# A change to a kernel

A Trainium2 kernel in Tile. Each change is traced through the code before it is run; then its result is given, and at the end why.

## The inputs

From the reference program:

~~~python
D_MODEL = 1024
BATCH = 1
SEQ = 256
DEPTH = 1
MEM_LEN = 256
D_CONV = D_MODEL
CONV_KERNEL = 31
D_SHORT = D_MODEL
SHORT_KERNEL = 3
D_POOL = D_MODEL
POOL_WINDOWS = (2, 4, 8, 16)
N_POOL_GROUPS = 4
POOL_GROUP = D_POOL // N_POOL_GROUPS
N_BRANCHES = 3
D_IN_PROJ = 2 * D_CONV + 3 * D_SHORT + D_POOL + N_BRANCHES * D_MODEL
N_XHEADS = 4
XHEAD_DIM = D_MODEL // N_XHEADS
N_EXPERTS = 32
TOP_K = 4
D_EXPERT = D_MODEL
SWIGLU_LIMIT = 7.0
SWIGLU_ALPHA = 1.702
EXPERT_BLOCK = 128
DEEPNORM_ALPHA = float((2 * DEPTH) ** 0.25)
DEEPNORM_BETA = float((8 * DEPTH) ** -0.25)
LN_EPS = 1e-5
DEPTH_2 = 2
HEAD_DIM = 64
N_SB_HEADS = 8
N_MOBA_HEADS = 8
N_ATT_HEADS = N_SB_HEADS + N_MOBA_HEADS
ATT_W = N_ATT_HEADS * HEAD_DIM
SB_QBLOCK = 128
MOBA_BLOCK = 256
MOBA_TOPK = 3
MOBA_QBLOCK = 32
N_RET_HEADS = 4
RET_DK = D_MODEL // N_RET_HEADS
RET_DV = 2 * RET_DK
RET_QK_W = N_RET_HEADS * RET_DK
RET_V_W = N_RET_HEADS * RET_DV
RET_CHUNK = 128
D_FF = -(-8 * D_MODEL // 768) * 256
def setup_inputs(seed=0):
    out = dict(first_inputs(seed))
    for name, value in second_inputs(seed + 1).items():
        if name != "x":
            out[name + "_2"] = value
    return out
def setup_inputs(seed=0):
    import zlib
    import numpy as np
    out = dict(_drawn_inputs(seed))
    spreads = {}
    factors = {'mem_ln_g': 4.962,
     'mem_ln_b': 2.891,
     'ln_a_b': 4.214,
     'b_a_out': 3.791,
     'b_gu': 8.0,
     'b_down': 8.0,
     'ret_gn_2': 2.883}
    for name, (base, spread) in spreads.items():
        noise = np.random.default_rng([zlib.crc32(name.encode()), seed]).standard_normal(out[name].shape)
        drawn = base * np.exp(spread * noise) if base else spread * noise
        out[name] = __import__('jax').numpy.asarray(drawn.astype(out[name].dtype))
    for name, factor in factors.items():
        out[name] = (out[name] * factor).astype(out[name].dtype)
    return out
~~~

## The kernel

This version passes the check below. Parts that the changes do not touch are left out, as marked.

~~~python
import math
from collections import deque
from contextlib import ExitStack
import numpy as np
import concourse.bass as bass
import concourse.tile as tile
from concourse import mybir
from concourse._compat import with_exitstack
F32 = mybir.dt.float32
F32R = mybir.dt.float32r
I32 = mybir.dt.int32
AF = mybir.ActivationFunctionType
# ... lines 13 to 15 left out
D = 1024
T = 256
NCH = 8
NE = 32
CAP = 64
DFF = 2816
NFF = DFF // 128
# ... lines 23 to 29 stand in the diff
QP = ()
HB = 3
PJ = (2, 2, 2, 3, 4, 4)
FIRST = 0
QKV = [('k', 0), ('q', 0), ('v', 0), ('k', 1), ('q', 1), ('v', 1)]
NB = 3
TP = 7
UTAP = 4
AHD = (0, 0, 0, 2)
AZ = 4
LAG = ((1, 1), (1, 1))
# ... lines 41 to 60 stand in the diff
    ("mem_ln_g", 8), ("mem_ln_b", 8), ("b_in", 72), ("conv_a_w", 31 * 8), ("conv_a_b", 8),
    ("ln_a_g", 8), ("ln_a_b", 8), ("b_a_out", 8), ("conv_b_w", 24), ("pool_scale", 8),
    ("ln1_g", 8), ("ln1_b", 8), ("ln2_g", 8), ("ln2_b", 8), ("ln3_g", 8), ("ln3_b", 8),
    ("ada_b_2", 96), ("norm_gains_2", 32), ("ret_gn_2", 16), ("final_norm_2", 8), ("c_2", 8),
# ... lines 65 to 74 left out
def _pack(slices):
    n = len(slices)
    while len(slices) % 16:
        slices.append(slices[-1])
# ... lines 79 to 90 left out
def host_layout(inp):
    A = {k: np.asarray(v) for k, v in inp.items()}
# ... lines 93 to 98 left out
    for n, w in VECS:
        v = A[n]
        if n == "conv_a_w":
# ... lines 102 to 109 left out
    sec = {"a1": 0, "a2": 1, "gb": 2, "gc": 3, "v": 4, "pool": 5, "ga": 6, "gb_": 7, "gc_": 8}
    def wi(s, j):
        return _slices(win, slice(sec[s] * 1024 + j * 256, sec[s] * 1024 + j * 256 + 256))
    sl = []
# ... lines 114 to 122 stand in the diff
        sl += wi("gc_", j)
    for j in range(4):
        sl += wi("gb_", j) + _slices(A["w_b_out"][0], _blk(j))
    for j in range(4):
        sl += wi("ga", j)
    for n, js in (("w_xk", (0, 4)), ("w_xv", (0, 4)), ("w_a_out", (0, 4)), ("w_mix_out", (0, 4)), ("w_xq", (0, 4)), ("w_xo", (0, 4))):
        for j in range(*js):
            sl += _slices(A[n][0], _blk(j))
    r["wpre"], _ = _pack(sl)
    ada = A["ada_w_2"].transpose(1, 0, 2).reshape(1024, 12288)
    r["wadb"] = np.ascontiguousarray(ada.T.reshape(24, 4, 128, 1024).transpose(0, 2, 1, 3))
    r["cb"] = np.ascontiguousarray(np.broadcast_to(A["c_2"], (128, 1024)))
# ... lines 135 to 137 left out
    sl = []
    for n, half in QKV:
        for j in range(2):
            sl += _slices({"k": wk, "q": wq, "v": wv}[n], _blk(2 * half + j))
    for rows in ((slice(512, 1024), slice(0, 512)) if FIRST else (slice(0, 512), slice(512, 1024))):
        for j in range(4):
            sl += _slices(A["att_w_o_2"][0][rows], _blk(j))
# ... lines 145 to 152 left out
    sl += ffn(0)
    ri = A["ret_w_in_2"][0]
    for h in range(4):
        for j in range(2):
            sl += _slices(ri, _blk(16 + 2 * h + j))
        sl += _slices(ri, _blk(h)) + _slices(ri, _blk(4 + h))
        for j in range(2):
            sl += _slices(ri, _blk(8 + 2 * h + j))
    for rows in (slice(0, 1536), slice(1536, 2048)):
        for j in range(4):
            sl += _slices(A["ret_w_o_2"][0][rows], _blk(j))
    sl += ffn(1)
    r["wpost"], _ = _pack(sl)
    r["rw"] = np.ascontiguousarray(A["router_w"][0].reshape(8, 128, NE).transpose(1, 0, 2))
    r["rb"] = np.ascontiguousarray(np.broadcast_to(A["router_b"][0][None], (128, NE)))
    r["wgu"] = np.ascontiguousarray(A["w_gu"][0].reshape(NE // 2, 2, NCH, 128, 2 * D).transpose(0, 2, 3, 1, 4))
# ... lines 169 to 180 left out
    cst.append(np.broadcast_to(ci.reshape(1, 64), (128, 64)))
# ... lines 182 to 193 left out
    caus = np.where(k[:, None] >= q[None, :], 0.0, NEG)
# ... lines 195 to 199 left out
    for h in range(4):
        lg = np.log1p(-(2.0 ** (-5.0 - h)))
        d = q[None, :] - k[:, None]
        d0 = np.where(d >= 0, np.exp(lg * np.maximum(d, 0)), 0.0)
# ... lines 204 to 207 left out
INS = ["xT", "memT", "cols", "wpre", "wadb", "cb", "wpost", "rw", "rb", "wgu", "wdn", "bgu", "bdn", "cst", "cst2", "cst3", "cst4", "dec"]
class Weights:
    GR = 4
    def __init__(self, B, dram, share):
        self.B, self.dram, self.share = B, dram, share
        self.i = self.j = 0
        self.ready = deque()
        self.ins = ()
# ... lines 216 to 219 left out
    def load(self, g, parts=None):
        if parts is None and (g in self.raw or g >= self.dram.shape[0]):
# ... lines 222 to 228 left out
    def split(self, eng=None):
        g, s = divmod(self.j, 16)
        self.load(g)
        nc = self.B.nc
        src = self.raw[g][:, s:s + self.GR, :]
        if self.aside and self.j // self.GR in self.aside:
            eng = nc.gpsimd
        if self.j in self.place:
            wh, wl = self.place.pop(self.j)
        else:
            wh = self.B.wp.tile([128, self.GR, 256], F32R, tag="wh", name="wh")
            wl = self.B.wp.tile([128, self.GR, 256], F32R, tag="wl", name="wl")
        self.ins = (nc.scalar.activation(wh, src, AF.Copy).ins,
                    (eng or nc.vector).tensor_tensor(wl, src, wh.bitcast(F32), op=ALU.subtract).ins)
        self.ready.append((wh, wl))
        self.j += self.GR
        if s + self.GR == 16:
            del self.raw[g]
    def prefetch(self, n, eng=None):
        while self.j < self.i + n * self.GR:
            self.split(eng)
    def next(self):
        k = self.i % self.GR
        if k == 0:
            if self.i == self.j:
                self.split()
            self.cur = self.ready.popleft()
        self.i += 1
        return self.cur[0][:, k, :], self.cur[1][:, k, :]
# ... lines 258 to 260 left out
def program(ctx: ExitStack, tc: tile.TileContext, A, out, stop=None):
# ... lines 262 to 265 left out
    V, S, G, PE = nc.vector, nc.scalar, nc.gpsimd, nc.tensor
    cp = ctx.enter_context(tc.tile_pool(name="cp", bufs=1))
    B.raw = ctx.enter_context(tc.tile_pool(name="raw", bufs=RB))
    tp = ctx.enter_context(tc.tile_pool(name="tp", bufs=TP))
    ps = ctx.enter_context(tc.tile_pool(name="ps", bufs=4, space=PSUM))
    def tmp(shape=(128, 256), tag="t", dt=F32, bufs=None):
        return tp.tile(list(shape), dt, tag=tag, name="tmp_" + tag, bufs=bufs)
    def psum(shape, tag="mm", bufs=None):
        return ps.tile(list(shape), F32, tag=tag, name="ps_" + tag, bufs=bufs)
    X0 = cp.tile([128, NCH, T], F32, name="X0")
# ... lines 276 to 291 left out
    def col(name, c, w=1):
        return cols[:, COL[name] + c:COL[name] + c + w]
    S.activation(tmp((128, 1), tag="junk", bufs=2), eps5, AF.Sigmoid)
# ... lines 295 to 299 left out
    bg = deque()
    def paced():
        es = ExitStack()
        for i in (*wst.ins, *also):
            es.enter_context(tc.issue_after(i))
        return es
# ... lines 306 to 313 left out
    spare = [lambda: None]
    class Part:
        def __init__(self, st, XH, XL, width):
            self.st, self.XH, self.XL, self.width = st, XH, XL, width
            self.pts = [psum([128, width]) for _ in range(2)]
            self.k = 0
        def run(self, n):
            for k in range(self.k, self.k + n):
                wh, wl = self.st.next()
# ... lines 323 to 328 left out
    def product(st, XH, XL, kcs, evac, taps=0, width=T, mid={}, rest=None, ahead=0):
        spare[0]()
        pts = [psum([128, width]) for _ in range(2)]
        n = len(kcs)
        with ExitStack() as es:
            for i, kc in enumerate(kcs):
                wh, wl = st.next()
                if i in mid:
                    es.enter_context(tc.issue_after(mid[i]()))
# ... lines 338 to 349 left out
        if rest is None:
            out()
        else:
            rest.append(out)
        pump(taps % 2)
    def product_tok(st, XH, XL, kcs, evac, taps=0):
        spare[0]()
        pts = [psum([128, 256]) for _ in range(2)]
        n = len(kcs)
        for i, kc in enumerate(kcs):
            wh, wl = st.next()
# ... lines 361 to 373 left out
    def columns(H, L, *vs):
        for k, v in enumerate(vs):
            split(H[:, :, T + k], L[:, :, T + k], v)
    def scaled(H, L, c, x, g):
        i = S.activation(H[:, c, :T], x, AF.Copy, scale=g)
        V.scalar_tensor_tensor(L[:, c, :T], x, g, H[:, c, :T].bitcast(F32), op0=ALU.mult, op1=ALU.subtract)
        return i.ins
# ... lines 381 to 384 left out
    def split(dst_h, dst_l, src):
        return (S.activation(dst_h, src, AF.Copy).ins,
                V.tensor_tensor(dst_l, src, dst_h.bitcast(F32), op=ALU.subtract).ins)
    def behind(*ins):
        es = ExitStack()
        for i in ins:
            es.enter_context(tc.issue_after(i))
        return es
    def spread(dst, v, E):
        for t in range(2):
            d = tmp((128, 128))
            if E is S:
                i = S.activation(d, ident, AF.Copy, scale=v[:, t:t + 1])
            else:
                i = E.tensor_scalar(d, ident, v[:, t:t + 1], None, op0=ALU.mult)
            j = PE.matmul(dst[:, t * 128:t * 128 + 128], ones, d, start=True, stop=True)
        return j.ins
    class Stat:
        def __init__(self, center):
            self.center = center
            self.n = 0
            self.ins = None
            self.t = tp.tile([128, 2, T], F32, tag="stat", name="stat", bufs=2)
            self.late = []
        def add(self, r):
            n = self.n
            self.n += 1
            sq = self.t[:, 0, :]
            q = sq if n == 0 else tmp(tag="sq", bufs=2) if n > 5 else tmp()
            self.ins = S.activation(q, r, AF.Square).ins
            if n > 5:
                self.late.append((q, r))
            elif n == 0:
                if self.center:
                    G.tensor_copy(self.t[:, 1, :], r)
            else:
                if self.center:
                    G.tensor_tensor(self.t[:, 1, :], self.t[:, 1, :], r, op=ALU.add)
                G.tensor_tensor(sq, sq, q, op=ALU.add)
        def finish(self, eps, bank=False):
            self.sums()
            self.roots(eps, bank)
            return self.nm
        def sums(self):
            with behind(self.ins):
                S.activation(tmp((128, 1), tag="junk", bufs=2), eps5, AF.Sqrt)
            self.e = e = psum([128, 2, 2], tag="st", bufs=2)
            for i in range(1 + self.center):
                for t in range(2):
                    w = slice(128 * t, 128 * t + 128)
                    xs = [self.t[:, i, w]] + [x[i][:, w] for x in self.late]
                    for n, x in enumerate(xs):
                        i_ = PE.matmul(e[:, i, t:t + 1], x, mean[:, 0:1], start=(n == 0), stop=(n == 2))
            return i_.ins
        def roots(self, eps, bank=False):
            e = self.e
            rs = tmp((128, 2), tag="rs", bufs=2)
            mu = None
            if self.center:
                nm, m2 = tmp((128, 2), tag="nm", bufs=2), tmp((128, 2), tag="m2", bufs=2)
                V.tensor_scalar(nm, e[:, 1], -1.0, None, op0=ALU.mult)
                V.tensor_tensor(m2, nm, nm, op=ALU.mult)
                V.tensor_tensor(rs, e[:, 0], m2, op=ALU.subtract)
                S.activation(rs, rs, AF.Sqrt, bias=eps)
                if bank:
                    both = psum([128, 2, T], tag="st", bufs=2)
                    mu = both[:, 0]
                    spread(mu, nm, S)
                else:
                    b = psum([128, T], tag="st", bufs=2)
                    spread(b, nm, V)
                    mu = tmp(tag="mu", bufs=1)
                    S.activation(mu, b, AF.Copy)
            else:
                S.activation(rs, e[:, 0], AF.Sqrt, bias=eps)
            V.reciprocal(rs, rs)
            b = both[:, 1] if bank else psum([128, T], tag="st", bufs=2)
            i_ = spread(b, rs, S)
            self.nm = mu, b
            return i_
    line = []
    def normal(src, dst, H, L, c, nm, g, b, func=None, bank=False):
        mu, rs = nm
        x = src[:, c, :]
        if c == 0:
            line.clear()
# ... lines 471 to 477 stand in the diff
            y = psum([128, T], tag="tp", bufs=2)
            S.activation(y, t, func, bias=b)
            line.append(split(H[:, c, :], L[:, c, :], y)[1])
            return
        if H is not None:
            S.activation(H[:, c, :], t, AF.Identity, bias=b)
            line.append(V.scalar_tensor_tensor(L[:, c, :], t, b, H[:, c, :].bitcast(F32), op0=ALU.add, op1=ALU.subtract).ins)
        if dst is not None:
            if H is None and c % 2:
                S.activation(dst[:, c, :], t, AF.Identity, bias=b)
            else:
                G.tensor_scalar(dst[:, c, :], t, b, None, op0=ALU.add)
# ... lines 490 to 492 left out
    ADA = cp.tile([128, 96], F32, name="ADA")
    late = deque([*range(6), 8, 9, 6, 7, 10, 11, 14, 15, 12, 13, 16, 17, 20, 21, 18, 19, 22, 23])
    vec = [None, 0, 0]
# ... lines 496 to 510 stand in the diff
    def vector_ada(n=1):
        for _ in range(n):
            if vec[0] is None:
                if not coming:
                    ada_load()
                if not coming:
                    return
                vec[:] = [coming[0][0], 0, coming.popleft()[1]]
# ... lines 519 to 533 stand in the diff
    rwx = cp.tile([128, NCH, 33], F32, name="rwx")
    rc = cp.tile([128, 2, NE], F32, name="rc")
    gain_ = cp.tile([128, 4, 8], F32, name="gain_")
    sc = cp.tile([128, NCH, 4], F32, name="sc")
    kc = cp.tile([128, 4], F32, name="kc")
    k12 = cp.tile([128, 2, NCH], F32, name="k12")
    mod = ADA.rearrange("p (l s c) -> p l s c", l=2, s=6)
    def gain(n):
        l, i = divmod(n, 2)
        V.scalar_tensor_tensor(gain_[:, n], mod[:, l, 1 + 3 * i], 1.0, col("norm_gains_2", 8 * n, 8), op0=ALU.add, op1=ALU.mult)
    def norm_constants():
        g, b = col("ln3_g", 0, 8), col("ln3_b", 0, 8)
        G.memset(sc[:, :, 0], 1.0 / D)
        V.scalar_tensor_tensor(sc[:, :, 1], g, 1.0 / D, g, op0=ALU.mult, op1=ALU.mult)
        V.scalar_tensor_tensor(sc[:, :, 2], g, 1.0 / D, b, op0=ALU.mult, op1=ALU.mult)
        V.scalar_tensor_tensor(sc[:, :, 3], b, 1.0 / D, b, op0=ALU.mult, op1=ALU.mult)
        p = psum([128, NCH, 4], tag="tp", bufs=2)
# ... lines 551 to 554 left out
        V.tensor_tensor(k12[:, 0], g, gain_[:, 0], op=ALU.mult)
        V.tensor_tensor(k12[:, 1], b, gain_[:, 0], op=ALU.mult)
    def router_constants():
        rw = tmp((128, NCH, NE))
        nc.sync.dma_start(rw, A["rw"])
# ... lines 560 to 568 stand in the diff
        for k in range(NCH):
# ... lines 570 to 575 stand in the diff
        B.wp = wp
        def pair(tag, dt=F32):
            t = pre.tile([128, 2, NCH, T], F32, tag=tag, name="pair" + tag)
            t = t if dt is F32 else t.bitcast(dt)
# ... lines 580 to 582 left out
        cvap = pre.tile([128, NCH * (T + 288)], F32, tag="B", name="cvap")
        CV = cvap[:, :NCH * T].rearrange("p (c t) -> p c t", c=NCH)
        ap_ = cvap[:, NCH * T:].rearrange("p (c t) -> p c t", c=NCH)
        XH, XL = pair("A", F32R)
        for h in range(2):
            s = slice(4 * h, 4 * h + 4)
            split(XH[:, s], XL[:, s], X0[:, s])
# ... lines 590 to 599 stand in the diff
                w = ap_[:, c, 2 + k:2 + k + T]
                t = tmp(tag="n", bufs=NB)
                S.activation(t, w, AF.Copy, scale=col("conv_a_w", c * 31 + k))
                if side:
                    G.tensor_tensor(side[0], side[0], t, op=ALU.add)
# ... lines 605 to 615 stand in the diff
            product(wst, XH, XL, R8, lambda m, p: a1.append(p), taps=TAPS[0])
            def glu(m, p, j=j):
                c = 2 * j + m
                sg = tmp()
                S.activation(sg, p, AF.Sigmoid, bias=col("b_in", 8 + c))
                V.scalar_tensor_tensor(ap_[:, c, 32:32 + T], a1[m], col("b_in", c), sg, op0=ALU.add, op1=ALU.mult)
            product(wst, XH, XL, R8, glu, taps=TAPS[0])
            conv_ops(2 * j)
            conv_ops(2 * j + 1)
        PH, PL = pair("C", F32R)
        pads = cp.tile([128, 3 * 544 + 516], F32, tag="z", name="pads")
# ... lines 627 to 634 stand in the diff
            for i in range(j + 1):
                sh = 1 << i
                d = wa[i % 2]
                G.tensor_tensor(d[:, :, 16:], src[:, :, 16:], src[:, :, 16 - sh:272 - sh], op=ALU.add)
# ... lines 639 to 643 left out
            G.tensor_tensor(hd, src[:, :, 16:32], cinv[:, 16 * j:16 * j + 16].unsqueeze(1).to_broadcast([128, 2, 16]), op=ALU.mult)
            G.tensor_tensor(pd[:, :, 0:16], hd, up[:, :, 16:32], op=ALU.subtract)
            split(PH[:, 2 * j:2 * j + 2], PL[:, 2 * j:2 * j + 2], pd)
        YH, YL = pair("D", F32R)
# ... lines 648 to 654 stand in the diff
                S.activation(t, p, AF.Identity, bias=col("b_in", 24 + 2 * j + m))
                gcs.append(t)
            product(wst, XH, XL, R8, gate_c, taps=TAPS[2])
            us = []
            def v_bc(m, p, j=j):
                c = 2 * j + m
                q = cvp[m]
                V.scalar_tensor_tensor(q[:, 2:], p, col("b_in", 32 + c), gcs[m], op0=ALU.add, op1=ALU.mult)
                u = tmp()
                S.activation(u, q[:, 0:T], AF.Copy, scale=col("conv_b_w", c * 3))
                for k in (1, 2):
                    V.scalar_tensor_tensor(u, q[:, k:k + T], col("conv_b_w", c * 3 + k), u, op0=ALU.mult, op1=ALU.add)
                us.append(u)
            product(wst, XH, XL, R8, v_bc, taps=TAPS[2])
            def gate_b(m, p, j=j):
                c = 2 * j + m
                y = tmp()
# ... lines 672 to 677 stand in the diff
                c = 2 * g + m
                S.activation(M[:, c, :], p, AF.Copy, scale=col("pool_scale", c))
            product(wst, PH, PL, [2 * g, 2 * g + 1], pw, taps=TAPS[3])
        for j in range(4):
            def gcm(m, p, j=j):
                c = 2 * j + m
                sg = tmp()
# ... lines 685 to 690 stand in the diff
        for c in range(NCH):
            st.add(MT[:, c, :])
        for j in range(4):
            gs = []
            def gate(m, p, j=j):
                sg = tmp()
                S.activation(sg, p, AF.Sigmoid, bias=col("b_in", 56 + 2 * j + m))
                gs.append(sg)
# ... lines 699 to 705 left out
        nm = st.finish(eps5, True)
        MH, ML = pair("C", F32R)
        for c in range(NCH):
            normal(MT, None, MH, ML, c, nm, col("mem_ln_g", c), col("mem_ln_b", c), bank=True)
        SG, KT = pair("D")
        for j in range(4):
            def ga(m, p, j=j):
                S.activation(SG[:, 2 * j + m, :], p, AF.Sigmoid, bias=col("b_in", 48 + 2 * j + m))
            product(wst, XH, XL, R8, ga, taps=TAPS[7])
        def keys(j):
            def kk(m, p):
                S.activation(KT[:, 2 * j + m, :], p, AF.Copy)
            product(wst, MH, ML, R8, kk, taps=TAPS[8])
        def vals(j):
            def vv(t, p):
                S.activation(VT[:, j, t, :], p, AF.Copy)
            product_tok(wst, MH, ML, R8, vv, taps=TAPS[8])
        VT = cvap[:, NCH * T:2 * NCH * T].rearrange("p (j t n) -> p j t n", j=4, t=2)
# ... lines 724 to 741 stand in the diff
        QH, QL = pair("C", F32R)
        for j in range(4):
            def ya(m, p, j=j):
                c = 2 * j + m
                t = tmp()
                V.scalar_tensor_tensor(t, p, col("b_a_out", c), SG[:, c, :], op0=ALU.add, op1=ALU.mult)
                x = tmp()
# ... lines 749 to 759 stand in the diff
        columns(H1, L1, col("ln1_g", 0, 8), col("ln1_b", 0, 8))
        QT = SG
        st = Stat(True)
        for j in range(4):
            def ev(m, p, j=j):
                c = 2 * j + m
                V.scalar_tensor_tensor(X1[:, c, :], X0[:, c, :], ALPHA, p, op0=ALU.mult, op1=ALU.add)
                st.add(X1[:, c, :])
                st.ins = scaled(H1, L1, c, X1[:, c, :], col("ln1_g", c))
            product(wst, QH, QL, R8, ev)
        rb1 = tmp(tag="rb", bufs=1)
        st1 = st
        def roots1():
            r = st1.roots(eps5)
            S.activation(rb1, st1.nm[1], AF.Copy)
            return r
        if stop == "x1":
            return debug(X0)
        probs, turned, exp_ins = {}, {}, []
        def scores(h):
            sp = psum([128, 2, T], tag="tp", bufs=2)
# ... lines 781 to 788 left out
            for t in range(2):
                exp_ins[:] = [S.activation(e[:, t, :], sp[:, t, :], AF.Exp, bias=mx[:, t:t + 1], scale=1.0 / 16.0, accum_out=sm[:, t:t + 1]).ins]
            V.reciprocal(sm, sm)
            for t in range(2):
                E = V if t else G
                E.tensor_scalar(e[:, t, :], e[:, t, :], sm[:, t:t + 1], None, op0=ALU.mult)
# ... lines 795 to 804 left out
        def heads_out(h):
            pts = turned.pop(h)
            for m in range(2):
# ... lines 808 to 811 left out
                S.activation(OH[:, c, :], op, AF.Copy)
                V.tensor_tensor(OL[:, c, :], op, OH[:, c, :].bitcast(F32), op=ALU.subtract)
        moec = pre.tile([128, D], F32, tag="cb", name="moec")
# ... lines 815 to 826 left out
        for j in range(4):
            def qq(m, p, j=j):
                a = aside(p, 2)
                t = tmp()
                V.scalar_tensor_tensor(t, st1.nm[0], a[:, 0:1], p[:, :T], op0=ALU.mult, op1=ALU.add)
                V.tensor_tensor(t, t, rb1, op=ALU.mult)
                S.activation(QT[:, 2 * j + m, :], t, AF.Identity, bias=a[:, 1:2])
            product(wst, H1, L1, R8, qq, taps=6, width=T + 2, mid=mids.get(j, {}), rest=held if j == 0 else None)
            for c in range(3 * j - 3, min(NCH, 3 * j)):
                if c >= 0:
                    bg.append(lambda c=c: normal(X1, X0, None, None, c, (st1.nm[0], rb1), col("ln1_g", c), col("ln1_b", c)))
            for i, f in enumerate(steps):
                if 0 <= j - i:
                    bg.append(lambda f=f, h=j - i: f(h))
        pump(1000)
        with tc.issue_after(exp_ins[0]):
            S.activation(tmp((128, 1), tag="junk", bufs=2), eps5, AF.Sqrt)
        bg.append(lambda: heads_out(2))
        bg.append(lambda: turn_probs(3))
        bg.append(lambda: heads_out(3))
        x2t = single().rearrange("p (t a) n -> p t (a n)", t=2)
        lp = [psum([128, 33], tag="st", bufs=2) for _ in range(2)]
        ssq = tp.tile([128, T], F32, tag="sq", name="ssq", bufs=2)
        for j in range(4):
            def ev(m, p, j=j):
                c = 2 * j + m
                V.scalar_tensor_tensor(X0[:, c, :], X0[:, c, :], ALPHA, p, op0=ALU.mult, op1=ALU.add)
                if c == 0:
                    S.activation(ssq, X0[:, c, :], AF.Square)
                elif c < 6:
                    q = tmp()
                    S.activation(q, X0[:, c, :], AF.Square)
# ... lines 859 to 862 left out
            if j == 3:
                late_sq = tmp((128, 2, T), tag="pd2", bufs=1)
                for m in range(2):
                    S.activation(late_sq[:, m], X0[:, 6 + m, :], AF.Square)
            for m in range(2):
                c = 2 * j + m
                for t in range(2):
                    w = slice(t * 128, t * 128 + 128)
                    PE.matmul(lp[t], X0[:, c, w], rwx[:, c], start=(c == 0), stop=(c == 7))
            if j == 3:
                es = psum([128, 2], tag="tp", bufs=2)
                for t in range(2):
                    w = slice(t * 128, t * 128 + 128)
                    PE.matmul(es[:, t:t + 1], ssq[:, w], mean[:, 0:1], start=True, stop=False)
                    for m in range(2):
                        es_ins = PE.matmul(es[:, t:t + 1], late_sq[:, m, w], mean[:, 0:1], start=False, stop=(m == 1)).ins
            with tc.issue_after(es_ins) if j == 3 else ExitStack():
                p = psum([128, 2, 2, 128], tag="tp", bufs=2)
                for m in range(2):
                    for t in range(2):
                        PE.transpose(p[:, t, m], X0[:, 2 * j + m, t * 128:t * 128 + 128], ident)
                S.activation(x2t[:, :, 256 * j:256 * j + 256], p.rearrange("p t m n -> p t (m n)"), AF.Copy)
# ... lines 885 to 888 left out
        V.tensor_tensor(m2, nmu, nmu, op=ALU.mult)
        V.tensor_tensor(m2, es, m2, op=ALU.subtract)
        S.activation(sd, m2, AF.Sqrt, bias=eps5)
        V.reciprocal(sd, sd)
        L = cp.tile([128, 2, NE], F32, name="L")
# ... lines 894 to 898 left out
        V.tensor_tensor(nb, nmu, sd, op=ALU.mult)
        S.activation(x2t[:, 0], x2t[:, 0], AF.Identity, scale=sd[:, 0:1], bias=nb[:, 0:1])
        G.tensor_scalar(x2t[:, 1], x2t[:, 1], nmu[:, 1:2], sd[:, 1:2], op0=ALU.add, op1=ALU.mult)
    sums = {}
    def stats(c):
        if c == 0:
# ... lines 905 to 912 left out
            columns(*sums["u"], k12[:, 0], k12[:, 1], mod[:, 0, 0], mod[:, 0, 0])
        q = tmp()
        if c in QP:
            G.tensor_tensor(q, X0[:, c, :], X0[:, c, :], op=ALU.mult)
        else:
            sums["ins"] = S.activation(q, X0[:, c, :], AF.Square).ins
        scaled(*sums["u"], c, X0[:, c, :], k12[:, 0, c:c + 1])
        for k, x, w in (("a", X0[:, c, :], 3), ("q", q, 2)):
# ... lines 921 to 923 left out
    def begin(n):
        if not lead:
            w = B.raw.tile([128, 2, 8, 256], F32, tag="raw", name="wfirst").bitcast(F32R)
            post_w.place.update({4 * g: (w[:, 0, 4 * g:4 * g + 4], w[:, 1, 4 * g:4 * g + 4]) for g in range(2)})
            post_w.prefetch(2)
            lead.append(Part(post_w, *sums["u"], T + 4))
# ... lines 930 to 938 stand in the diff
    if stop == "x3":
        return debug(X0)
    wst = post_w
    wst.aside = ASIDE
    with tc.tile_pool(name="wp2", bufs=3, reuse_waits="tile") as wp, tc.tile_pool(name="post", bufs=1, reuse_waits="tile") as post:
        B.wp = wp
        nones = post.tile([128, 128], F32, name="nones")
        G.memset(nones, -1.0)
        HH = cp.tile([128, NCH, T], F32R, tag="z", name="HH")
        HL = post.tile([128, NCH, T], F32R, name="HL")
        first = deque()
        def project_h(evac, taps=0, into=None):
            if first:
                U, w, fix, mid = first.popleft()
# ... lines 953 to 958 left out
                if lead:
                    pts = lead.pop().pts
                    held.append(lambda: [out(m, pts[m]) for m in range(2)])
                    return
                product(wst, *U, R8, out, taps=taps if k > (UB - 2 if w == 2 else UB3 - 3) else max(taps, UTAP if w == 2 else UT), width=T + w, mid=mid, rest=held if k == UB - 1 and w == 2 else None)
                if chains and k == UB3 - CH:
                    chains.popleft()()
                if not first:
                    pump(1000)
                    bg.extend(backs)
                    backs.clear()
            else:
                product(wst, HH, HL, R8, evac, taps=taps)
        chains = deque()
        held = []
        def modulated(st, n):
            l, i = divmod(n, 2)
            columns(*st.U, mod[:, l, 3 * i], mod[:, l, 3 * i])
            rb = tmp(tag="rb", bufs=1)
            def roots():
                r = st.roots(eps6)
                S.activation(rb, st.nm[1], AF.Copy)
                return r
            def fix(p, y=None):
                a = aside(p, 1)
                t = tmp()
                y = tmp() if y is None else y
                i = V.tensor_tensor(t, p[:, :T], rb, op=ALU.mult).ins
                also[:] = [i, S.activation(y, t, AF.Identity, bias=a[:, 0:1]).ins]
# ... lines 988 to 994 stand in the diff
                chain()
                also.clear()
                return r
            for k in range(UB):
                first.append((st.U, 2, fix, {0: {6: st.sums}, 1: {2: roots_then}}.get(k, {})))
        def gated_add(n, XH, XL, kcs, part=False, taps=0):
# ... lines 1001 to 1006 left out
            for j in range(4):
                def ev(m, p, j=j):
                    c = 2 * j + m
                    V.scalar_tensor_tensor(X0[:, c, :], p, mod[:, l, 2 + 3 * i, c:c + 1], X0[:, c, :], op0=ALU.mult, op1=ALU.add)
                    if not part:
                        st.add(X0[:, c, :])
                    if U:
                        st.ins = scaled(*U, c, X0[:, c, :], gain_[:, n + 1, c:c + 1])
                product(wst, XH, XL, kcs, ev, taps=taps, ahead=AHD[j] if U else 0)
            return st
        def rotary(pts, cos, sin, dst):
            a, b, d, e = (tmp() for _ in range(4))
# ... lines 1019 to 1024 left out
        def ffn(st, n):
            modulated(st, n)
            with tc.tile_pool(name="ffn", bufs=1, reuse_waits="tile") as fp:
                FH = fp.tile([128, NFF, T], F32R, name="FH")
                FL = fp.tile([128, NFF, T], F32R, name="FL")
                for j in range(NFF // 2):
                    sgs = []
                    def gt(m, p):
                        sg = tmp()
                        S.activation(sg, p, AF.Silu)
                        sgs.append(sg)
                    project_h(gt)
                    def upp(m, p, j=j):
# ... lines 1038 to 1040 left out
                        split(FH[:, c, :], FL[:, c, :], x)
                    project_h(upp)
                return gated_add(n, FH, FL, list(range(NFF)))
        with behind(sums["ins"]):
            table = S.activation(tmp((128, 1), tag="junk", bufs=2), eps5, AF.Sqrt).ins
# ... lines 1046 to 1050 left out
        u = [tmp((128, 2), tag="u", bufs=8) for _ in range(6)]
        V.tensor_scalar(nmu3, s1, -1.0, None, op0=ALU.mult)
        V.tensor_tensor(u[0], s1, s1, op=ALU.mult)
        V.tensor_tensor(u[1], s2, u[0], op=ALU.subtract)
        S.activation(u[1], u[1], AF.Sqrt, bias=eps5)
        V.tensor_tensor(u[2], s4, nmu3, op=ALU.mult)
        V.scalar_tensor_tensor(u[2], u[2], 2.0, s3, op0=ALU.mult, op1=ALU.add)
# ... lines 1058 to 1060 left out
        V.tensor_tensor(u[2], u[2], rs3, op=ALU.mult)
        V.scalar_tensor_tensor(u[2], u[3], 2.0, u[2], op0=ALU.mult, op1=ALU.add)
        V.tensor_tensor(u[4], u[2], rs3, op=ALU.mult)
        root = S.activation(u[4], u[4], AF.Sqrt, bias=kc[:, 3:4]).ins
# ... lines 1065 to 1071 stand in the diff
            S.activation(nmb, nmc, AF.Copy)
            spread(rrc, rr3, V)
            i = spread(rmc, rm3, S)
# ... lines 1075 to 1086 stand in the diff
                G.tensor_tensor(y, t, w, op=ALU.add)
                also[:] = [i, j]
                return y
            V.tensor_tensor(t, t, rrc, op=ALU.mult)
            i = V.scalar_tensor_tensor(t, rmc, a[:, 1:2], t, op0=ALU.mult, op1=ALU.add).ins
# ... lines 1092 to 1107 stand in the diff
                    G.tensor_tensor(x, x, rsb, op=ALU.mult)
                    S.activation(x, x, AF.Identity, scale=col("ln3_g", c), bias=col("ln3_b", c))
                else:
                    V.scalar_tensor_tensor(x, x, col("ln3_g", c), rsb, op0=ALU.mult, op1=ALU.mult)
                    G.tensor_scalar(x, x, col("ln3_b", c), None, op0=ALU.add)
            for c in range(NCH):
                bg.append(lambda c=c: h0(c))
# ... lines 1115 to 1117 left out
            i = scale3()
            held.pop()()
            return i
        chains.append(chain3)
# ... lines 1122 to 1136 stand in the diff
            cm, sm_, caus3, strict = c2[:, 0:256], c2[:, 256:512], c2[:, 512:896], c2[:, 896:1024]
            ntri = c2[:, 1024:1152]
            OH = at.tile([128, NCH, T], F32R, name="OH")
# ... lines 1140 to 1142 left out
            def values(c, aT, VT, base):
# ... lines 1144 to 1150 left out
                S.activation(OH[:, c, :], p, AF.Copy)
# ... lines 1152 to 1158 left out
            def project(n, half, taps):
                KT, QT, VT = qkv[half]
                if n != "v":
                    dst = {"k": KT, "q": QT}[n]
                    for j in range(2):
                        into = None
                        if half == 0:
                            def ev(m, p, dst=dst, j=j):
                                S.activation(dst[:, 2 * j + m, :], p, AF.Copy, scale=0.125 if dst is QT else 1.0)
                            if dst is KT:
                                def into(m, j=j):
                                    return KT[:, 2 * j + m, :]
                        else:
                            got = []
                            def ev(m, p, dst=dst, j=j, got=got):
                                got.append(p)
# ... lines 1175 to 1178 left out
                for j in range(2):
                    def vv(t, p, j=j):
                        S.activation(VT[:, t, 256 * j:256 * j + 256], p, AF.Copy)
                    product_tok(wst, HH, HL, R8, vv, taps=taps)
            state, aT = {}, {}
            last_exp = [None]
            def sb_scores(h):
                c, x = divmod(h, 2)
                KT, QT, _ = qkv[0]
                row = slice(64 * x, 64 * x + 64)
                z = psum([128, 384], tag="tp", bufs=2)
# ... lines 1190 to 1193 left out
                S.activation(az, az, AF.Exp, scale=-1.0)
                S.activation(az, az, AF.Ln, bias=1.0)
# ... lines 1196 to 1211 left out
            def mb_scores(h):
                g, r = divmod(h, 4)
                KT, QT, _ = qkv[1]
                row = slice(32 * r, 32 * r + 32)
                sp_ = psum([128, 384], tag="tp", bufs=2)
# ... lines 1217 to 1223 left out
                for q in range(2):
                    w = slice(128 * q, 128 + 256 * q)
                    V.tensor_tensor_reduce(s[:, w], sp_[:, w], caus3[:, w], 0.125, 8.0 * NEG, op0=ALU.add, op1=ALU.max, accum_out=mx[:, q:q + 1])
                V.tensor_scalar(mx, mx, -1.0, None, op0=ALU.mult)
                for q in range(2):
                    w = slice(128 * q, 128 + 256 * q)
                    last_exp[0] = S.activation(s[:, w], s[:, w], AF.Exp, bias=mx[:, q:q + 1], accum_out=sm[:, q:q + 1])
# ... lines 1231 to 1243 left out
            def schedule(first, second, half):
                lag, late = LAG[half]
                for n in range(8 + lag + late):
                    if n < 8:
                        bg.append(lambda n=n: first(n))
                    if 0 <= n - lag < 8:
                        bg.append(lambda n=n: second(n - lag))
                    c, x = divmod(n - lag - late, 2)
                    if x == 1 and c >= 0:
                        bg.append(lambda c=c: values(4 * half + c, [aT.pop(2 * c), aT.pop(2 * c + 1)], qkv[half][2], 128 * c))
            pace[0] = True
            heads = {1: (mb_scores, mb_turn), 0: (sb_scores, sb_after)}
            for i, (n, half) in enumerate(QKV):
                if i == HB:
                    schedule(*heads[FIRST], FIRST)
                project(n, half, PJ[i])
            pump(1000)
            if FIRST:
                with tc.issue_after(last_exp[0].ins):
                    S.preload_act_table_set("natural_log_exp_and_others")
            schedule(*heads[1 - FIRST], 1 - FIRST)
            pump(PP)
            gated_add(0, OH, OL, list(range(4 * FIRST, 4 * FIRST + 4)), part=True, taps=PT)
# ... lines 1267 to 1269 left out
            st = gated_add(0, OH, OL, list(range(4 - 4 * FIRST, 8 - 4 * FIRST)))
        if stop == "y0":
            return debug(X0)
        st = ffn(st, 1)
        if stop == "f0":
            return debug(X0)
        modulated(st, 2)
        with tc.tile_pool(name="ret", bufs=1, reuse_waits="tile") as rt:
# ... lines 1278 to 1282 left out
            def retain(h, QR, KR, vt, sg):
# ... lines 1284 to 1289 left out
                def inner():
                    ip = psum([128, 384], tag="tp", bufs=2)
# ... lines 1292 to 1352 left out
        st = ffn(st, 3)
        nm = st.finish(eps6)
# ... lines 1355 to 1358 left out
def experts(tc, A, B, pre, mo, tmp, psum, X0, consts, Stat, normal, col, eps5, L, x2t, nmu, sd, bgu, es_ins, stats, spread, norm_constants, begin):
    nc = tc.nc
    V, S, G, PE = nc.vector, nc.scalar, nc.gpsimd, nc.tensor
# ... lines 1362 to 1368 left out
    def raw(shape, name):
# ... lines 1370 to 1375 left out
        if tag:
            return pre.tile(shape, F32, tag=tag, name=name)
# ... lines 1378 to 1417 left out
    V.tensor_tensor(eq, L, fourth, op=ALU.is_equal)
    V.tensor_tensor(gt, L, fourth, op=ALU.is_gt)
# ... lines 1420 to 1422 left out
    V.tensor_reduce(cnt, gt, axis=AX.X, op=ALU.add)
# ... lines 1424 to 1429 left out
    V.tensor_tensor(mask, mask, gt, op=ALU.add)
# ... lines 1431 to 1444 left out
        V.tensor_tensor(ex, ex, mask, op=ALU.mult)
    V.tensor_reduce(sm, ex, axis=AX.X, op=ALU.add)
# ... lines 1447 to 1483 left out
    acc = X0
    def residual():
# ... lines 1486 to 1488 left out
        mu = tmp(tag="mu", bufs=1)
# ... lines 1490 to 1530 left out
    def overflow_of(work, e, x):
        pc, gc = tmp((128, 2, 1), tag="mx"), tmp((128, 2, 1), tag="sm")
# ... lines 1533 to 1650 left out
~~~

## The check

Each version is built for the chip and then run in the instruction-level simulator with its race detector on. The run must end, and the outputs must be finite and agree with the reference within bounds. A version can fail by a data race, a semaphore race, a deadlock, NaN or inf, wrong values, a read of memory that it has not written, or a refusal by the build. The simulator fills memory that was never written with NaN and refuses most reads of bytes that still belong to an earlier tile. Tile gives a tile its slot at its first write; tiles of one tag take their slots in the order in which the code first writes them, while other ready work may be reordered; a deadlock over slots is found when the kernel is built.

## Change 1, to the kernel above

~~~diff
--- before.py
+++ after.py
@@ -23,7 +23,6 @@
 ALPHA = float(2.0 ** 0.25)
 NEG = -1e30
 BK = 1
-F3 = 1
 WD = 15
 SK = 7
 BG = (2, 2, 4)
@@ -41,20 +40,18 @@
 PP = 4
 PT = 9
 KH = 7
-DUE = '0001111111111111111'
+DUE = '00000011111111111122'
 UT = 6
 CH = 2
 RB = 5
 SCR = 256
 PAT = (None, 'A', None, 'D', 'B', None, None, 'C', None)
-POOLED = (0, 2)
-AHEAD = (1, 0)
-EARLY = '00000111111122222222'
+LEFT = (18, 0)
+EARLY = '11111111' + '1111' + '0000' + '0000' + '2222' + '1111' + '0000' + '0000'
 UB3 = 4
 K3 = 4
-GA = (1, 3, 5, 7)
-GB = ()
-ASIDE = (3, 5, 7, 9)
+ASIDE = (2, 3, 4, 5, 6, 7, 8, 9, 10, 11)
+SILU = 5
 TAPS = (6, 6, 6, 3, 8, 7, 7, 8, 8)
 UB = 4
 VECS = [
@@ -114,9 +111,7 @@
     for j in range(4):
         sl += wi("a1", j) + wi("a2", j)
     for j in range(4):
-        sl += wi("pool", j)
-    for j in range(4):
-        sl += wi("gc", j) + wi("v", j) + wi("gb", j)
+        sl += wi("pool", j) + wi("gc", j) + wi("v", j) + wi("gb", j)
     for g in range(4):
         sl += _slices(A["pool_w"][0, g], slice(0, 256))
     for j in range(4):
@@ -471,7 +466,7 @@
         if mu is not None:
             E = G if c % 3 == 2 and not bank else V
             E.tensor_tensor(x, x, mu, op=ALU.add)
-        t = tmp(tag="n", bufs=NB)
+        t = psum([128, T], tag="tp", bufs=2) if bank and mu is None else tmp(tag="n", bufs=NB)
         with behind(*line[-2:-1]):
             V.scalar_tensor_tensor(t, x, g, rs, op0=ALU.mult, op1=ALU.mult)
         if func is not None:
@@ -496,15 +491,14 @@
     coming = deque()
     cbs = []
     where = [0]
-    def silu_c(pool, after=None):
+    def silu_c(pool):
         cb = pool.tile([128, D], F32, tag="cb", name="cb")
         nc.sync.dma_start(cb, A["cb"])
-        with paced() if after is None else behind(after):
-            i = S.activation(cb, cb, AF.Silu).ins
+        with paced():
+            S.activation(cb, cb, AF.Silu)
         cbs[:] = [cb]
-        return i
     def ada_load():
-        if late:
+        if len(late) > LEFT[where[0]]:
             w, g = B.raw.tile([128, 4, D], F32, tag="raw", name="wadb"), late.popleft()
             nc.sync.dma_start(w, A["wadb"][g])
             coming.append((w, g))
@@ -519,15 +513,11 @@
             w, i, g = vec
             k = 4 * g + i
             with paced():
-                if i < POOLED[where[0]]:
-                    G.tensor_tensor(w[:, i, :], w[:, i, :], cbs[0], op=ALU.mult)
-                    S.activation(w[:, i, :], w[:, i, :], AF.Copy, accum_out=ADA[:, k:k + 1])
-                else:
-                    V.tensor_tensor_reduce(w[:, i, :], w[:, i, :], cbs[0], 1.0, 0.0, op0=ALU.mult, op1=ALU.add, accum_out=ADA[:, k:k + 1])
+                V.tensor_tensor_reduce(w[:, i, :], w[:, i, :], cbs[0], 1.0, 0.0, op0=ALU.mult, op1=ALU.add, accum_out=ADA[:, k:k + 1])
                 if i == 3:
                     V.tensor_tensor(ADA[:, k - 3:k + 1], ADA[:, k - 3:k + 1], col("ada_b_2", k - 3, 4), op=ALU.add)
             vec[1] += 1
-            if i == 2 and AHEAD[where[0]] and len(late) > 18:
+            if i == 2:
                 ada_load()
             if i == 3:
                 vec[0] = None
@@ -560,9 +550,11 @@
         nc.sync.dma_start(rc[:, 1], A["rb"])
         rwb = tmp((128, NCH, NE))
         G.memset(rwx[:, :, NE:], 1.0 / D)
+        yield
         for k in range(NCH):
             G.tensor_scalar(rwx[:, k, :NE], rw[:, k], col("ln2_g", k), None, op0=ALU.mult)
             G.tensor_scalar(rwb[:, k], rw[:, k], col("ln2_b", k), None, op0=ALU.mult)
+        yield
         p = psum([128, 2, NE], tag="tp", bufs=2)
         for k in range(NCH):
             PE.matmul(p[:, 0], ones, rwx[:, k, :NE], start=(k == 0), stop=(k == NCH - 1))
@@ -570,6 +562,7 @@
             PE.matmul(p[:, 1], ones, rwb[:, k], start=(k == 0), stop=(k == NCH - 1))
         V.tensor_tensor(rc[:, 1], p[:, 1], rc[:, 1], op=ALU.add)
         V.tensor_copy(rc[:, 0], p[:, 0])
+        yield
     mid = ctx.enter_context(ExitStack())
     pre = mid.enter_context(tc.tile_pool(name="pre", bufs=1, reuse_waits="tile"))
     with tc.tile_pool(name="wp", bufs=3, reuse_waits="tile") as wp:
@@ -590,10 +583,14 @@
         nc.sync.dma_start(cst, A["cst"])
         for c in range(NCH):
             G.memset(ap_[:, c, 0:32], 0.0)
+        accs = {}
         def conv_ops(c):
-            acc = CV[:, c, :]
+            def acc():
+                if c // 2 not in accs:
+                    accs[c // 2] = psum([128, 2, T], tag="tp", bufs=2)
+                return accs[c // 2][:, c % 2, :]
             def first():
-                S.activation(acc, ap_[:, c, 2:2 + T], AF.Identity, bias=col("conv_a_b", c), scale=col("conv_a_w", c * 31))
+                S.activation(acc(), ap_[:, c, 2:2 + T], AF.Identity, bias=col("conv_a_b", c), scale=col("conv_a_w", c * 31))
             bg.append(first)
             side = []
             def other(k):
@@ -605,11 +602,11 @@
                 else:
                     side.append(t)
             def tap(k):
-                V.scalar_tensor_tensor(acc, ap_[:, c, 2 + k:2 + k + T], col("conv_a_w", c * 31 + k), acc, op0=ALU.mult, op1=ALU.add)
+                V.scalar_tensor_tensor(acc(), ap_[:, c, 2 + k:2 + k + T], col("conv_a_w", c * 31 + k), acc(), op0=ALU.mult, op1=ALU.add)
             for k in range(1, 31):
                 bg.append(lambda k=k, f=other if k % 3 == 2 else tap: f(k))
-            bg.append(lambda: G.tensor_tensor(acc, acc, side[0], op=ALU.add))
-            bg.append(lambda: cst_.add(acc))
+            bg.append(lambda: V.tensor_tensor(CV[:, c, :], acc(), side[0], op=ALU.add))
+            bg.append(lambda: cst_.add(CV[:, c, :]))
         cst_ = Stat(True)
         for j in range(4):
             a1 = []
@@ -627,8 +624,8 @@
         up, *wa = (pads[:, 544 * i:544 * i + 544].rearrange("p (m t) -> p m t", m=2) for i in range(3))
         for t in (up, *wa):
             G.memset(t[:, :, 0:16], 0.0)
-        for j in range(4):
-            def pool_in(m, p, j=j):
+        def pooling(j):
+            def pool_in(m, p):
                 S.activation(up[:, m, 16:], p, AF.Identity, bias=col("b_in", 40 + 2 * j + m))
             product(wst, XH, XL, R8, pool_in, taps=TAPS[1])
             src = up
@@ -648,7 +645,7 @@
         cvp = [pads[:, 1632 + 258 * i:1890 + 258 * i] for i in range(2)]
         for t in cvp:
             G.memset(t[:, 0:2], 0.0)
-        for j in range(4):
+        def gated(j):
             gcs = []
             def gate_c(m, p, j=j):
                 t = tmp()
@@ -672,6 +669,9 @@
                 V.scalar_tensor_tensor(y, p, col("b_in", 16 + c), us[m], op0=ALU.add, op1=ALU.mult)
                 split(YH[:, c, :], YL[:, c, :], y)
             product(wst, XH, XL, R8, gate_b, taps=TAPS[2])
+        for j in range(4):
+            pooling(j)
+            gated(j)
         M = single()
         for g in range(4):
             def pw(m, p, g=g):
@@ -685,6 +685,12 @@
                 S.activation(sg, p, AF.Sigmoid, bias=col("b_in", 64 + c))
                 G.tensor_tensor(M[:, c, :], M[:, c, :], sg, op=ALU.mult)
             product(wst, XH, XL, R8, gcm, taps=TAPS[4])
+        silu_c(pre)
+        early_due = deque(int(x) for x in EARLY)
+        def early():
+            vector_ada(early_due.popleft())
+        ada_load()
+        spare[0] = early
         MT = B.raw.tile([128, NCH, T], F32, tag="raw", name="MT")
         nc.scalar.dma_start(MT, A["memT"])
         st = Stat(True)
@@ -724,18 +730,11 @@
         for j in range(4):
             keys(j)
         pump(1000)
-        silu_c(pre)
-        early_due = deque(int(x) for x in EARLY)
-        def early():
-            n = early_due.popleft()
-            if len(early_due) == 15:
-                ada_load()
-            vector_ada(n)
-        spare[0] = early
         pace[0] = False
         nm = cst_.finish(eps5, True)
         for j in range(4):
             vals(j)
+        routing = router_constants()
         AH, AL = pair("A", F32R)
         for c in range(NCH):
             normal(CV, None, AH, AL, c, nm, col("ln_a_g", c), col("ln_a_b", c), func=AF.Silu, bank=True)
@@ -749,11 +748,12 @@
                 G.tensor_tensor(x, M[:, c, :], t, op=ALU.add)
                 split(QH[:, c, :], QL[:, c, :], x)
             product(wst, AH, AL, R8, ya)
+            if j < 3:
+                next(routing)
         if stop == "m":
             for c in range(NCH):
                 V.tensor_tensor(M[:, c], QH[:, c].bitcast(F32), QL[:, c].bitcast(F32), op=ALU.add)
             return debug(M)
-        router_constants()
         X1 = CV
         H1 = cp.tile([128, NCH, T + 2], F32R, tag="z", name="H1")
         L1 = pre.tile([128, NCH, T + 2], F32R, tag="A", name="L1")
@@ -930,9 +930,7 @@
         lead[0].run(n)
     post_w = Weights(B, A["wpost"], 0)
     spare[0] = lambda: None
-    while vec[0]:
-        vector_ada()
-    assert len(late) == 18 and not coming
+    assert not vec[0] and not coming
     with tc.tile_pool(name="moe", bufs=1, reuse_waits="tile") as mo:
         experts(tc, A, B, pre, mo, tmp, psum, X0, (ident, tri, iota, ones, mean), Stat, normal, col, eps5, L, x2t, nmu, sd, bgu, es_ins, stats, spread, norm_constants, begin)
     mid.close()
@@ -988,7 +986,7 @@
                 return y
             def chain():
                 for c in range(NCH):
-                    bg.append(lambda c=c: normal(X0, None, HH, HL, c, (None, rb), gain_[:, n, c:c + 1], mod[:, l, 3 * i, c:c + 1]))
+                    bg.append(lambda c=c: normal(X0, None, HH, HL, c, (None, st.nm[1]), gain_[:, n, c:c + 1], mod[:, l, 3 * i, c:c + 1], bank=True))
             def roots_then():
                 r = roots()
                 held.pop()()
@@ -1065,7 +1063,7 @@
         V.reciprocal(rm3, u[4])
         V.tensor_tensor(rr3, rm3, rs3, op=ALU.mult)
         nmb = tmp(tag="mu", bufs=1)
-        nmc, rrc, rmc, rsc = (psum([128, T], tag=t, bufs=2) for t in ("tp", "st", "st", "tp"))
+        nmc, rrc, rmc, rsc = (b[:, i] for b in (psum([128, 2, T], tag="st", bufs=2) for _ in range(2)) for i in range(2))
         rsb = tmp(tag="sq", bufs=2)
         def scale3():
             spread(nmc, nmu3, S)
@@ -1075,12 +1073,14 @@
             i = spread(rsc, rs3, G)
             S.activation(rsb, rsc, AF.Copy)
             return i
+        n3 = [0]
         def fix3(p, y=None):
             a = aside(p, 3)
             t = tmp()
             y = tmp() if y is None else y
             V.scalar_tensor_tensor(t, nmb, a[:, 0:1], p[:, :T], op0=ALU.mult, op1=ALU.add)
-            if F3:
+            n3[0] += 1
+            if n3[0] % 2:
                 i = V.tensor_tensor(t, t, rrc, op=ALU.mult).ins
                 w = tmp()
                 j = S.activation(w, rmc, AF.Identity, scale=a[:, 1:2], bias=a[:, 2:3]).ins
@@ -1092,16 +1092,17 @@
             also[:] = [i, S.activation(y, t, AF.Identity, bias=a[:, 2:3]).ins]
             return y
         def chain3():
+            pairs = {}
             def h0(c):
                 a = X0[:, c, :]
-                E = G if c in GA else V
-                E.tensor_tensor(a, a, nmb, op=ALU.add)
-                w, v = (tmp(tag="n", bufs=NB) for _ in range(2))
+                V.tensor_tensor(a, a, nmc, op=ALU.add)
+                if c % 2 == 0:
+                    pairs[0] = psum([128, 2, T], tag="tp", bufs=2)
+                w, v = pairs[0][:, c % 2], tmp(tag="n", bufs=NB)
                 S.activation(w, rmc, AF.Identity, scale=k12[:, 1, c:c + 1], bias=mod[:, 0, 0, c:c + 1])
                 V.scalar_tensor_tensor(v, a, k12[:, 0, c:c + 1], rrc, op0=ALU.mult, op1=ALU.mult)
-                E = G if c in GB else V
-                E.tensor_tensor(v, v, w, op=ALU.add)
-                split(HH[:, c, :], HL[:, c, :], v)
+                V.tensor_tensor(w, v, w, op=ALU.add)
+                split(HH[:, c, :], HL[:, c, :], w)
             def back(c):
                 x = X0[:, c, :]
                 if BK:
@@ -1122,15 +1123,21 @@
         for k in range(UB3):
             first.append((sums["u"], 4, fix3, {1: {K3: now}}.get(k, {})))
         due = deque(int(x) for x in DUE)
+        cbp = post.tile([128, D], F32, name="cbp")
+        nc.sync.dma_start(cbp, A["cb"])
+        calls = [0]
         def later():
+            if calls[0] == SILU:
+                with paced():
+                    i = S.activation(cbp, cbp, AF.Silu).ins
+                cbs[:] = [cbp]
+                with tc.issue_after(i):
+                    S.preload_act_table_set("natural_log_exp_and_others")
+                ada_load()
+            calls[0] += 1
             vector_ada(due.popleft() if due else 1)
         spare[0] = later
         where[0] = 1
-        if FIRST:
-            silu_c(post, root)
-        else:
-            with tc.issue_after(silu_c(post, root)):
-                S.preload_act_table_set("natural_log_exp_and_others")
         with tc.tile_pool(name="att", bufs=1, reuse_waits="tile") as at:
             c2 = at.tile([128, A["cst2"].shape[1]], F32, name="cst2")
             nc.scalar.dma_start(c2, A["cst2"])
~~~

### Trace

1. Hunks in order.
- Constants: `F3`, `POOLED`, `AHEAD`, `GA`, `GB` go; `DUE`, `EARLY` (32 digits) and `ASIDE` change; `LEFT`, `SILU` are new.
- Host order: pool, gc, v, gb slices interleave per j.
- `normal`: `t` goes to PSUM tag "tp" when `bank and mu is None`.
- `silu_c` loses `after`; `ada_load` is gated by `LEFT`; `vector_ada` is VectorE only and loads at `i == 2`.
- `router_constants` becomes a generator with three yields.
- Conv accumulators move from `CV` to [128,2,T] "tp" tiles, one bank per channel pair.
- `pooling(j)` and `gated(j)` interleave.
- `silu_c(pre)`, `early` and the first `ada_load` move ahead of `MT` (tags "cb", "raw").
- The drain loop becomes an assert.
- `chain` uses `st.nm[1]` with `bank=True`.
- `nmc, rrc, rmc, rsc` are packed into two "st" tiles; `fix3` alternates forms; `h0` keeps `w` in "tp".
- `cbp` is new in `post`, with its Silu inside `later`.

2. Weight order. The host lays out pool j, gc j, v j, gb j. The device runs `pooling(j)`, then `gate_c`, `v_bc`, `gate_b`. The orders match. `up`, `wa` use `pads` columns 0 to 1631 and `cvp` 1632 to 2147, which are disjoint.

3. Conv operands. `first` has ScalarE write fp32 to PSUM. `tap` reads `ap_` from SBUF and `acc()` from PSUM, one PSUM tensor input. The last add moved from GpSimd to VectorE, which is needed because GpSimd cannot reach PSUM. `other` uses only SBUF tiles. `CV[:, c, :]` is written by that add before `cst_.add` reads it.

4. Do the accumulators block "tp" (2 slots)? `accs[0..3]` are allocated in queue order, and each ends at the add of its odd channel. Each channel queues 33 items, 264 in all.
- Items start after product 2. The remaining GLU products pump 6×6=36.
- 16 pool and gated products ×6 give 96 (total 132); pw 4×1=4 (136); gcm 4×8=32 (168).
- The gate loop's taps are in left-out lines. At 7 each for 8 products the total is 224, then ga 4×8 gives 256.
- `pump(1000)` after `keys` clears any remainder.
The first other printed "tp" user is the Silu `normal` on `CV`, after that pump. The memory `normal` has `mu` set and no `func`, so it uses tag "n". At most two "tp" tiles are live.

5. Count of `early` calls against 32 digits: gate loop 8, ga 4, keys 4, vals 4, ya 4, mix 4, qq 4, xo 4 gives 36, four more than the digits. The passing code resolves this. From vals onward the same count gives 4+4+4+4+4=20, equal to its 20-digit `EARLY`. The new calls before vals are therefore gate loop + ga + keys. The gate loop's product lines (699 to 705) are partly left out. The host lists `gb_` and `w_b_out` slices for each j, and each product consumes one 256-column block, so that loop has 8 products, 16 calls come before vals, and 36 in all.

6. Recount of the new string: '11111111' 8, then '1111', '0000', '0000', '2222', '1111', '0000', '0000', seven groups of 4, 28. The total is 36, not 32; step 1 and step 5 miscounted. The groups map to gate 8, ga, keys, vals, ya, mix, qq, xo. The deque never runs empty. The digit sum is 8+4+8+4=24 steps, six groups of four.

7. ADA loads. `late` holds 24 entries and a load happens while `len(late) > 18`. The first load leaves 23. The `i == 2` loads of groups 0 to 4 leave 18, and that of group 5 is refused. After 24 steps `vec[0]` is None and `coming` is empty, so the assert holds. Groups 0 to 5 give `ADA[:, 0:24]`, which holds `mod[:,0,0]` and `mod[:,0,1]`, written before `norm_constants` and `stats`.

8. Raw slots (RB=5). Steps 1 to 12 finish groups 0 to 2, and group 3 is loaded at step 11. It stays held through keys and vals until ya. With `MT` live until the memory `normal`, up to two ADA tiles plus `MT` leave two slots for weight groups. Group 0's readers need `cb`, written earlier, and `paced()` puts them behind the newest weight splits. `MT`'s readers do not wait on later weights apart from engine order, and they are issued before ga. The `load` prefetch depth is left out; no cycle shows in the printed lines. `cb` is last read in the mix loop, before `moec` takes tag "cb".

9. Router generator. Three `next` calls at j=0,1,2 run all three segments, and the third stops at the last `yield`. `rw` (tag "t", 7 slots) is written in segment 1 and read in segment 2. Writes between them come from ya at j=1: two `t`, two `x`, four tiles. `rwb` is first written in segment 2 and read in segment 3, with four more tiles between. Live at the peak are `rw` or `rwb` plus short-lived tiles, under 7. `rwx` and `rc` are complete before the router matmuls.

10. Packed "st" banks. Tile A holds `nmc, rrc` and tile B `rmc, rsc`. Is `sums["all"]`, the source of `s1..s4`, still holding a slot? Its allocation is left out. The passing code needed two "st" slots for `rrc, rmc` at once, and A and B ask for the same two; A is first written one spread earlier. That spread needs `nmu3`, but the other readers of the sums (`u[0..3]`) are issued before `scale3` and need nothing from it. Each spread has `start=True, stop=True`, which clears bits and leaves the neighbouring data intact. Tile serializes same-bank accesses by two engines within a tensor.

11. `h0`. `V.tensor_tensor(a, a, nmc)` has one PSUM input; the `rrc` op has one; `V.tensor_tensor(w, v, w)` has one. ScalarE reads `rmc` and writes `w` in another tile. `split` reads `w` from PSUM with `HH` in SBUF. `pairs[0]` is set at c=0,2,4,6 before use. The `back` items read SBUF `rsb`. `project_h` pumps everything at `not first`, and the score tiles on "tp" are scheduled at i=3, later.

12. `chain`. With `mu` None the add is skipped, so `x` is SBUF `X0`, `rs` is the single PSUM input and `t` is PSUM. `H` comes from ScalarE and `L` from a VectorE op with `t` as its only PSUM input; `dst` is None, so GpSimd never sees `t`. `roots_then` calls `roots()` before `chain()`, so `st.nm` is set. That bank holds one "st" slot until the items drain, at `not first` at the latest, before the next statistic's `sums`. Any "st" use in retention is left out.

13. `later`. Calls 0 to 5 have digit 0. Call 5 writes the Silu, sets `cbs` and loads; the first reduce is at call 6, so the stale `cb` is never read. Deadlines: digits 6 to 17 give 12 steps, calls 18 and 19 give 16. Groups 8, 9, 6, 7 take 16 steps. The gate `mod[:,0,2]` is columns 16 to 23, already written. `gain(1)` needs columns 32 to 39 (groups 8, 9, done at call 13), before the second `gated_add` starting near call 15. `modulated(st,1)` needs groups 6, 7, done by call 18 or 19. Counting 11 projections (one taken from `lead`) and 8 output products gives calls 0 to 18, totalling 14 steps, two short. The old string has 19 digits with sum 16, the new one 20 digits with sum 16. If the first QKV product does not call `later`, there are 19 calls.

14. Following that: with 19 calls, group 7 has columns 28, 29 only when `columns(*st.U, mod[:,0,3], ...)` reads columns 24 to 31. The old 19 digits summing to exactly 16 agree with 19 calls. The printed lines show `lead.pop()` returning without `product`, and `Part` not calling `spare`. So calls are 11+4+4=19, the last digit is consumed after `columns`, and columns 30, 31 are read unwritten, 28, 29 without bias. `UB3`, lines 953 to 958 and 1267 to 1269 show no extra call.

15. Weighing. Steps 2 to 12 close. Step 14 finds a read of `ADA[:, 30:32]` traced before its write, on every schedule. Unwritten memory holds NaN, but the read of unwritten bytes is met first. An unseen extra call would rescue it. The forecast is an unwritten read.

Verdict before the run: it reads memory that it has not written, or goes out of bounds (chance of passing: 14 in 100).

### Result

The version read memory that it had not written, or went out of bounds.

~~~text
RuntimeError: Attempt to read data for sbuf tensor ADA_88 (id: 15) accessed memory that's partially uninitialized
~~~

## Trying a fix

Step 14 found this: `ADA_88` is the tile `ADA`, "partially uninitialized". Nineteen calls take 14 of the 16 steps in `DUE`, and `columns` in `modulated(st, 1)` needs all 16. The repair keeps `SILU` at 5 and packs 16 steps into nineteen digits.

~~~diff
--- before.py
+++ after.py
@@ -41,5 +41,5 @@
 PT = 9
 KH = 7
-DUE = '00000011111111111122'
+DUE = '0000002221111111111'
 UT = 6
 CH = 2
~~~

The digits are six 0, three 2 and ten 1: nineteen digits, sum 16. Eight steps are done after call 10 and sixteen after call 18, as in the passing string, so both pairs of groups are complete by the same calls and later calls match too. The first step still follows the load at call 5. New risks are denser use of the raw slots around calls 6 to 8, and a second fault among the PSUM moves that the first one hid. Chance of passing: 77 in 100.

The patched version passed the check.

The pass confirms that `'0000002221111111111'` removes the unwritten read in the simulator; the patched version was not run on a chip. It is a cure: all 16 steps are traced before `columns` reads them. It gives up the late twos and the twentieth digit, so steps bunch at calls 6 to 8, and keeps the rest of the change. That exactly nineteen calls precede the read rests in part on left-out lines.

## Why change 1 failed

The rule comes from the code: once `spare[0]` is `later`, each `spare[0]()` call takes one digit of `DUE` while any are left (1 after that) and traces that many `vector_ada` steps, and an `ADA` column has no writer until its step is traced. The kernel before the change was protected by its own string, whose 19 digits summed to 16.

A chip would be harmed (not run): the read would take leftover SBUF bytes for two shift columns and bias-free values for two more.

The trace in hindsight. Steps 13 and 14 decided it. False: step 1, "`EARLY` (32 digits)", and step 5, "four more than the digits"; `EARLY` has 36 digits for 36 calls, as step 6 corrected. Step 9's "`rw` or `rwb`" is also wrong: in the second segment both are live, since `rwb` is written there while `rw` is still read for later `k`. Step 13's "done by call 18 or 19" is too loose: with the new string call 18 brings the total only to 14 steps, and groups 6 and 7 are complete at call 19. Step 14's "show no extra call" rested on left-out lines; the failure with 14 steps in the first 19 digits and the pass with 16 there support 19 calls. Steps 4, 5, 8, 10 and 12 also rested partly on left-out lines. The pass of the patched version, which differs in one line, settles, for the simulator, the doubts over "tp", "st" and raw slots and the `EARLY` count. The message settles unwritten read against NaN.

To carry over. When a digit string that paces deferred writes is edited, count the calls that consume it before each reader, excluding branches that return without calling the hook, and sum only those digits against the steps that reader needs.
